# A change to a kernel

A Trainium2 kernel in Tile. Each change is traced through the code before it is run; then its result is given, and at the end why.

## The inputs

From the reference program:

~~~python
D_MODEL = 1024
BATCH = 1
SEQ = 256
DEPTH = 1
PLE_DIM = 256
HEAD_DIM = 64
D_MIX = D_MODEL
SB_HEADS = D_MIX // 2 // HEAD_DIM
RET_HEADS = D_MIX // 2 // HEAD_DIM
SB_WIDTH = SB_HEADS * HEAD_DIM
RET_WIDTH = RET_HEADS * HEAD_DIM
D_IN = 3 * SB_WIDTH + 4 * RET_WIDTH
Q_BLOCK = 128
RET_CHUNK = 128
ROPE_BASE = 10000.0
N_EXPERTS = 32
TOP_K = 4
D_EXPERT = D_MODEL
SWIGLU_LIMIT = 7.0
SWIGLU_ALPHA = 1.702
MOE_BLOCK = 128
EPS = 1e-6
DEPTH_2 = 2
CHUNK = 64
N_MIXERS = 2
N_LAYERS_A = (DEPTH_2 + 1) // 2
N_LAYERS_B = DEPTH_2 // 2
SGU_BLOCK = 128
SGU_WIDTH = 2 * D_MODEL
SGU_GROUPS = 16
SGU_GROUP_DIM = SGU_WIDTH // SGU_GROUPS
RWKV_HEAD_DIM = 64
RWKV_HEADS = D_MODEL // RWKV_HEAD_DIM
DECAY_LORA = 64
AAA_LORA = 64
MV_LORA = 32
GATE_LORA = 128
FFN_HIDDEN = 4 * D_MODEL
RMS_EPS = 1e-6
LN_EPS = 1e-5
GN_EPS = 64e-5
_drawn_inputs = setup_inputs
def setup_inputs(seed=0):
    out = dict(first_inputs(seed))
    for name, value in second_inputs(seed + 1).items():
        if name != "x":
            out[name + "_2"] = value
    return out
def setup_inputs(seed=0):
    import zlib
    import numpy as np
    out = dict(_drawn_inputs(seed))
    spreads = {}
    factors = {'sb_q_gain': 3.634,
     'sb_k_gain': 2.885,
     'b_up_gate': 5.627,
     'b_down': 6.476,
     'g_ple_norm': 8.0,
     'sgu_b_in_2': 6.988,
     'sgu_ln_g_2': 5.258,
     'sgu_ln_b_2': 8.0,
     'rwkv_w_lora_a_2': 8.0,
     'rwkv_w_lora_b_2': 8.0,
     'rwkv_a0_2': 7.311,
     'rwkv_k_k_2': 29.043,
     'rwkv_k_a_2': 5.419,
     'rwkv_ln_g_2': 6.317,
     'rwkv_ln_b_2': 28.106}
    for name, (base, spread) in spreads.items():
        noise = np.random.default_rng([zlib.crc32(name.encode()), seed]).standard_normal(out[name].shape)
        drawn = base * np.exp(spread * noise) if base else spread * noise
        out[name] = __import__('jax').numpy.asarray(drawn.astype(out[name].dtype))
    for name, factor in factors.items():
        out[name] = (out[name] * factor).astype(out[name].dtype)
    return out
~~~

## The kernel

This version passes the check below. Parts that the changes do not touch are left out, as marked.

~~~python
from contextlib import ExitStack
from itertools import chain
import numpy as np
import concourse.bass as bass
import concourse.tile as tile
from concourse import mybir
F32 = mybir.dt.float32
F32R = mybir.dt.float32r
BF16 = mybir.dt.bfloat16
I32 = mybir.dt.int32
U32 = mybir.dt.uint32
AF = mybir.ActivationFunctionType
ALU = mybir.AluOpType
AX = mybir.AxisListType
S = 256
D = 1024
KD = D // 128
# ... lines 18 to 24 left out
LOOK = 2
# ... lines 26 to 81 left out
    strict, incl, one = q[:, None] < q[None, :], q[:, None] <= q[None, :], np.ones((64, 64))
# ... lines 83 to 95 left out
    out, at = {}, 0
# ... lines 97 to 107 left out
class Net:
    def __init__(self, tc, ctx, a):
# ... lines 110 to 113 left out
        self.small = ctx.enter_context(tc.tile_pool(name="small", bufs=2))
# ... lines 115 to 159 left out
    def get(self):
        _, v, room = self.live.pop(0)
# ... lines 162 to 174 left out
    def split(self, src, pool, tag, bufs, engine=None):
        shape = [128] + list(src.shape[1:])
        hi = pool.tile(shape, F32R, tag=tag + "h", name=tag + "h", bufs=bufs)
        lo = pool.tile(shape, F32R, tag=tag + "l", name=tag + "l", bufs=bufs)
        return self.split_to(src, hi, lo, engine)
    def split_to(self, src, hi, lo, engine=None):
        nc = self.nc
        nc.scalar.activation(out=hi, in_=src, func=AF.Copy)
        (engine or nc.vector).tensor_tensor(lo, src, hi.bitcast(F32), op=ALU.subtract)
        return hi, lo
    def fill(self, engine=None):
        while self.gp and len(self.grans) < LOOK and self.live and self.live[0][0] in "TW":
            self.fill_one(engine)
    def fill_one(self, engine=None, parts=1):
        shape = self.next_half().shape
        hi, lo = (self.gp.tile(list(shape), F32R, tag=t, name=t, bufs=LOOK + 1) for t in ("gh", "gl"))
        self.fill_to(hi, lo, engine, parts)
    def next_half(self):
        kind, w, _ = self.live[0]
# ... lines 194 to 197 left out
    def fill_to(self, hi, lo, engine=None, parts=1):
# ... lines 199 to 215 left out
    def granules(self, ctx, side="right"):
        if self.gp:
            return
        self.gp = ctx.enter_context(self.tc.tile_pool(name="gran", bufs=1, side=side))
# ... lines 220 to 224 left out
    def mm3(self, out, stat, mov, first, last):
        mm = self.nc.tensor.matmul
        mm(out, stat[0], mov[0], start=first, stop=False)
        mm(out, stat[0], mov[1], start=False, stop=False)
        mm(out, stat[1], mov[0], start=False, stop=last)
    def bank(self, tag, bufs, shape=(128, 512)):
        return self.ps.tile(list(shape), F32, tag=tag, name=tag, bufs=bufs)
    def acc(self):
        return self.bank("acc", 4)
# ... lines 234 to 248 left out
    def col(self, name):
        o, n = self.coff[name]
        return self.ct[:, o : o + n]
# ... lines 252 to 254 left out
    def load_tables(self, n, pool, engine=None, more=0):
        at, width = offsets([(name, v.shape[1]) for name, v in const_tables()[n].items()])
        t = pool.tile([128, width + more], F32, name=f"tab{n}")
        (engine or self.nc.scalar).dma_start(out=t, in_=self.a[f"consts{n}"])
# ... lines 259 to 261 left out
    def tab(self, name):
        return self.tabs[name]
# ... lines 264 to 289 left out
    def factors(self, rs=None, rstd=None):
# ... lines 291 to 293 left out
            rs = self.small.tile([128, NT], F32, tag="rs", name="rs")
# ... lines 295 to 318 left out
    def turn(self, x, n):
        banks = [self.ms(), self.ms()] if n else [self.tp(), self.tp()]
# ... lines 321 to 326 left out
    def turned(self, banks, n, evac, between=None):
# ... lines 328 to 334 left out
    def halves_T(self, x, evac, between=None):
        banks, self.ahead = self.ahead or self.turn(x, 0), None
# ... lines 337 to 340 left out
        def late(meanwhile=lambda: None):
            banks = self.turn(x, 1)
# ... lines 343 to 345 left out
    def to_T3(self, x, gain, pool, between=None):
        nc = self.nc
        hi = pool.tile([128, KD, S], F32R, tag="xTh", name="xTh")
        lo = pool.tile([128, KD, S], F32R, tag="xTl", name="xTl")
# ... lines 350 to 353 left out
    def proj_T(self, get, nk, finish, begun=None, then=None, by_token=False):
        pp = {(t, c): self.acc() for c in range(2) for t in range(NT)}
# ... lines 356 to 379 left out
    def chunk_T(self, x, after={}):
        pp = [self.acc() for t in range(NT)]
# ... lines 382 to 390 left out
    def chunk_W(self, x, finish, after={}):
        pp = [self.acc() for m in range(4)]
        for k0 in range(0, KD, 4):
            for m0 in range(0, 4, 2):
                w = self.gran()
                order = [(m, kk) for m in range(2) for kk in range(4)] if k0 else [(m, kk) for kk in range(4) for m in range(2)]
                for m, kk in order:
                    k = k0 + kk
                    self.mm3(pp[m0 + m][:, :S], [v[:, kk, m * 128 : (m + 1) * 128] for v in w], [v[:, k] for v in x], k == 0, k == KD - 1)
                if k0:
                    for m in range(2):
                        finish(m0 + m, pp[m0 + m][:, :S])
                n = k0 // 2 + m0 // 2
                if n in after:
                    after[n]()
    def chunk_raw(self, x, finish, after={}):
        pp = [self.acc() for m in range(4)]
        for k0 in range(0, KD, 4):
            w = self.get()
            for m0 in range(0, 4, 2):
                order = [(m, kk) for m in range(2) for kk in range(4)] if k0 else [(m, kk) for kk in range(4) for m in range(2)]
                for m, kk in order:
                    k, ms = k0 + kk, slice((m0 + m) * 128, (m0 + m + 1) * 128)
                    self.nc.tensor.matmul(pp[m0 + m][:, :S], w[:, kk, ms], x[:, k], start=k == 0, stop=k == KD - 1)
                if m0:
                    self.free()
                if k0:
                    for m in range(2):
                        finish(m0 + m, pp[m0 + m][:, :S])
                n = k0 // 2 + m0 // 2
# ... lines 421 to 448 left out
    def mixers(self, x, xs, room, begin, moe_consts):
        with ExitStack() as ctx, ExitStack() as early:
            self.granules(ctx, "left")
            mr = ctx.enter_context(self.tc.tile_pool(name="mxr", bufs=1))
            mp = early.enter_context(self.tc.tile_pool(name="mx", bufs=1, side="right"))
            def done():
                early.close()
                self.extend(room.enter_context(self.tc.tile_pool(name="more", bufs=1, side="right")), MORE)
# ... lines 457 to 463 left out
    def rope_tables(self, mp, pos_i, rope):
# ... lines 465 to 469 left out
        for t in range(NT):
            nc.vector.tensor_scalar(ang[:, 0, t], self.tab("inv_freq"), pos[:, t : t + 1], None, op0=ALU.mult)
# ... lines 472 to 491 left out
        for nm, gname in (("rq", "rq_gain"), ("rk", "rk_gain")):
            tab = mp.tile([128, 2, NT, 64], F32, name="rope" + nm)
            for half in range(2):
                for i in range(2):
                    src = half if i == 0 else 1 - half
                    g = self.row(gname)[:, src * 32 : src * 32 + 32].unsqueeze(1).to_broadcast([128, NT, 32])
                    nc.vector.scalar_tensor_tensor(
                        tab[:, i, :, half * 32 : half * 32 + 32], sc[:, 1 - i], -1.0 if i and not half else 1.0, g, op0=ALU.mult, op1=ALU.mult
                    )
            rope[nm] = tab
            yield
    def _mixers(self, x, xs, mp, mr, done, begin, moe_consts):
        nc = self.nc
        H, HD = 8, 64
        ident = self.tab("ident")
# ... lines 507 to 513 left out
        nc.vector.tensor_scalar(sbq, self.col("sbq"), 0.125, None, op0=ALU.mult)
        self.load_rows()
        pos_i = self.load_positions(mp)
        xT, late = self.to_T3(x, self.col("g_mix"), mr, lambda: self.fill_one(parts=2))
        rgT = mr.tile([128, 4, S], F32, name="rgT")
        raws, psum, T, V, rope = {}, {}, {}, {}, {}
        def chunk(nm):
            pp = psum[nm] = [self.acc() for t in range(NT)]
# ... lines 522 to 528 left out
        def heads(nm):
# ... lines 530 to 532 left out
            for t in range(NT):
# ... lines 534 to 536 left out
                nc.scalar.activation(out=flat(raw[:, t]), in_=pp[t], func=AF.Copy, scale=rs_x[:, t : t + 1])
# ... lines 538 to 540 left out
            if nm[0] == "r":
                nc.vector.tensor_tensor(rs, rs, self.tab(nm + "_dec"), op=ALU.mult)
# ... lines 543 to 545 left out
            if nm[0] == "r":
                rot = mp.tile([128, NT, H, HD], F32, name="rot", tag="raw", bufs=3)
                tab = [rope[nm][:, i].unsqueeze(2).to_broadcast([128, NT, H, HD]) for i in range(2)]
                for t in range(NT):
                    tmp = mp.tile([128, H, HD], F32, name="tmp", tag="sq", bufs=3)
                    for half in range(2):
                        o, i = slice(half * 32, half * 32 + 32), slice(32 - half * 32, 64 - half * 32)
                        nc.gpsimd.tensor_tensor(tmp[:, :, o], raw[:, t, :, i], tab[1][:, t, :, o], op=ALU.mult)
                    nc.vector.tensor_tensor(rot[:, t], raw[:, t], tab[0][:, t], op=ALU.mult)
# ... lines 555 to 560 left out
        def heads_T(nm):
            raw = raws[nm]
            out = T[nm] = qT if nm[1] == "q" else mp.tile([128, 4, S], F32, name="kT", tag="kT")
            for pr in range(0, 4, 2):
# ... lines 565 to 569 left out
                if nm[1] == "q":
                    for h in range(2):
                        hs = slice(64 * h, 64 * h + 64)
                        o = out[hs, pr : pr + 2, h]
                        nc.scalar.activation(out=o, in_=p3[hs], func=AF.Copy, scale=sbq[hs] if nm == "aq" else 1.0)
                else:
                    nc.scalar.activation(out=out[:, pr : pr + 2], in_=p3, func=AF.Copy, scale=self.col("sbk") if nm == "ak" else 1.0)
                yield
        def values(nm):
            v = V[nm] = mp.tile([128, NT, 576], F32, name=nm)
            nc.gpsimd.memset(v[:, :, 512:], 0.0)
            for t in range(NT):
                nc.scalar.activation(out=v[:, t, :512], in_=psum[nm][t], func=AF.Copy, scale=rs_x[:, t : t + 1])
# ... lines 583 to 591 left out
        def sb_scores():
            for h in range(H):
                nc.vector.tensor_tensor(z[:, h], scores("a", h), self.tab("sbneg"), op=ALU.add)
# ... lines 595 to 597 left out
        def softplus():
# ... lines 599 to 601 left out
            for zf, sf in parts:
                nc.scalar.activation(out=sf, in_=sf, func=AF.Ln, bias=1.0)
                nc.vector.scalar_tensor_tensor(sf, zf, 0.0, sf, op0=ALU.max, op1=ALU.add)
                yield
        def sb_weights(h0):
            for h in range(h0, h0 + 4):
                p = self.ms()
                s = sp[h // 4][:, h % 4]
                nc.tensor.matmul(p[:, :384], self.tab("ge"), s, start=True, stop=False)
                nc.tensor.matmul(p[:, 128:256], self.tab("ones"), s[:, 256:384], start=False, stop=True)
# ... lines 612 to 614 left out
        def sb_values(pr0):
            av = V["av"]
            for pr in (pr0, pr0 + 1):
# ... lines 618 to 625 left out
                nc.scalar.activation(out=catT[:, pr], in_=p[:, :256], func=AF.Copy)
                yield
        def ret_scores(i):
            s = scs[i] = mp.tile([128, 4, 384], F32, name=f"scs{i}", tag=f"sp{i}")
            for h in range(4):
                nc.vector.tensor_tensor(s[:, h], scores("r", 4 * i + h), self.tab("retmask"), op=ALU.mult)
                yield
        def ret_values(t):
            for h0 in range(0, H, 4):
# ... lines 635 to 645 left out
                nc.scalar.activation(out=yb[:, t, h0 : h0 + 4], in_=p.rearrange("p (j d) -> p j d", j=4)[:, :, :64], func=AF.Copy)
                yield
        def gate(rsb):
            pp = [self.acc() for m in range(4)]
            for k0 in range(0, KD, 4):
                for m0 in range(0, 4, 2):
                    w = self.gran()
                    for m in range(m0, m0 + 2):
                        for kk in range(4):
                            k = k0 + kk
                            self.mm3(
                                pp[m][:, :S], [v[:, kk, (m - m0) * 128 : (m - m0 + 1) * 128] for v in w], [v[:, k] for v in xT],
# ... lines 658 to 662 left out
        def normed(t, engine=nc.vector):
# ... lines 664 to 677 left out
        def yb_T():
            for pr in range(0, 4, 2):
# ... lines 680 to 683 left out
                for j in range(2):
                    o = catT[:, 4 + pr + j]
                    nc.scalar.activation(
                        out=o, in_=pt[:, j * S : (j + 1) * S], func=AF.Identity, scale=self.col("gn_g")[:, pr + j : pr + j + 1],
                        bias=self.col("gn_b")[:, pr + j : pr + j + 1],
# ... lines 689 to 721 left out
        after = normed(1, nc.gpsimd)
# ... lines 723 to 735 left out
    def route(self, x, mp, tp_):
        nc = self.nc
        hT = tp_.tile([128, KD, S], F32, name="mhT", tag="mhT")
        rs = mp.tile([128, NT], F32, name="mrs")
# ... lines 740 to 746 left out
        sums = tp_.tile([128, NT], F32, name="sums")
        hot = tp_.tile([128, NT, 4, EXP], F32, name="hot")
        wr = self.wr.rearrange("p k e -> p (k e)")
        banks = [self.acc() for t in range(NT)]
        def evac(k, p):
            g = self.col("g_ffn")[:, k : k + 1]
            if k % 2:
                nc.scalar.activation(out=hT[:, k], in_=p, func=AF.Copy, scale=g)
            else:
                nc.vector.tensor_scalar(hT[:, k], p, g, None, op0=ALU.mult)
        def logits(t, n):
            for k in range(4 * n, 4 * n + 4):
                nc.tensor.matmul(
                    banks[t][:, :128], hT[:, k, t * 128 : (t + 1) * 128], wr[:, k * EXP : k * EXP + 128], start=k == 0, stop=k == KD - 1
# ... lines 761 to 764 left out
        iota = self.tab("iota")[:, :EXP].unsqueeze(1).to_broadcast([128, 4, EXP])
        def chosen(t):
            logits(t, 1)
            nc.vector.scalar_tensor_tensor(lg[:, t], banks[t][:, :EXP], rs[:, t : t + 1], self.row("b_router"), op0=ALU.mult, op1=ALU.add)
# ... lines 769 to 776 left out
        self.expert_biases(tp_.tile([128, NT, D], F32, name="bias", tag="mhT"))
# ... lines 778 to 801 left out
    def down_biases(self, x, gates, pool):
# ... lines 803 to 805 left out
        for t in range(NT):
            nc.tensor.transpose(p[:EXP, t * 128 : (t + 1) * 128], gates[:, t], self.tab("ident"))
        nc.scalar.activation(out=gT, in_=p[:EXP, :S], func=AF.Copy)
# ... lines 809 to 816 left out
    def moe_consts(self, res):
# ... lines 818 to 823 left out
        nc.gpsimd.tensor_copy(self.lt16, self.tab("lt"))
# ... lines 825 to 827 left out
        nc.gpsimd.tensor_copy(self.sel16, self.tab("sel")[:96])
# ... lines 829 to 844 left out
    def onehot(self, slots, rs, engine=None):
        o = self.ma.tile([128, NT, 2, CAP], F32, name="oh", tag="oh")
        for i, (rank, e) in enumerate(slots):
            for t in range(NT):
                (engine or self.nc.gpsimd).tensor_scalar(
                    o[:, t, i], self.tab("slot"), rank[:, t, e : e + 1], rs[:, t : t + 1], op0=ALU.is_equal, op1=ALU.mult
                )
        return o.rearrange("p t i s -> p t (i s)")
    def gated_onehot(self, slots, gates, engine=None):
        g = self.ma.tile([128, NT, 2, CAP], F32, name="go", tag="go")
        for i, (rank, e) in enumerate(slots):
            for t in range(NT):
                (engine or self.nc.gpsimd).tensor_scalar(
                    g[:, t, i], self.tab("slot"), rank[:, t, e : e + 1], gates[:, t, e : e + 1], op0=ALU.is_equal, op1=ALU.mult
# ... lines 859 to 866 left out
    def gained(self, c, p, xeT):
        nc = self.nc
        k = 4 * c
        g = self.col("g_ffn")[:, k : k + 4]
# ... lines 871 to 881 left out
    def gather_late(self, o, xs, xeT):
        banks = [self.ms() for _ in range(2)]
        for c, p in enumerate(banks):
            self.gathered(c, p, o, xs)
            yield
        for c, p in enumerate(banks):
            self.gained(c, p, xeT)
    def gate_T(self, go, goT):
        nc = self.nc
        p = self.tp()
        for t in range(NT):
            nc.tensor.transpose(p[:, t * 128 : (t + 1) * 128], go[:, t], self.tab("ident"))
        nc.scalar.activation(out=goT, in_=p[:, :S], func=AF.Copy)
# ... lines 895 to 897 left out
    def up(self, sel, xeT, pieces, between=(), behind=None, at=None, gap=()):
        nc = self.nc
        between = iter(between)
        banks = [self.acc() for _ in range(4)]
        for k in range(KD):
            w = next(pieces)
            for n, p in enumerate(banks):
# ... lines 905 to 910 left out
            elif k == at:
                for _ in between:
                    pass
        for _ in between:
# ... lines 915 to 918 left out
        for n, p in enumerate(banks):
# ... lines 920 to 925 left out
        def gated(c):
            g, l = (self.mp.tile([128, 256], F32, name=t, tag=t, bufs=2) for t in "gl")
            o = h[:, c : c + 256]
            half = slice(c % 512, c % 512 + 256)
            nc.vector.tensor_scalar(g, banks[c // 512][:, half], 7.0, None, op0=ALU.min)
            nc.scalar.activation(out=o, in_=g, func=AF.Sigmoid, scale=1.702)
            yield
            nc.vector.tensor_scalar(l, banks[2 + c // 512][:, half], 7.0, -7.0, op0=ALU.min, op1=ALU.max)
# ... lines 934 to 938 left out
        def turned(k, n):
            p = self.tp()
            for j in range(n):
                nc.tensor.transpose(p[:, j * 128 : (j + 1) * 128], hs[:, (k + j) // 2, (k + j) % 2], self.tab("ident"))
            nc.scalar.activation(out=hT[:, k : k + n].rearrange("p j s -> p (j s)"), in_=p[:, : n * 128], func=AF.Copy)
# ... lines 944 to 955 left out
        for _ in gap:
            pass
        return hT, {2: lambda: turned(4, 4)}
    def down(self, h, pieces):
        nc = self.nc
        hT, rest = h
        banks = [self.acc() for _ in range(2)]
        for k in range(KD):
# ... lines 964 to 967 left out
            for c, p in enumerate(banks):
# ... lines 969 to 975 left out
        for c, p in enumerate(banks):
            nc.scalar.activation(out=y[:, c * 512 : (c + 1) * 512], in_=p, func=AF.Copy)
        return y
    def down_last(self, x, h, pieces, goT):
# ... lines 980 to 982 left out
        more = self.combine(x, y, goT)
        for c in range(2):
            p = self.acc()
# ... lines 986 to 1001 left out
            if not c:
                nc.scalar.activation(out=o, in_=p, func=AF.Copy)
        next(pieces)
        self.later(lambda: nc.scalar.activation(out=o, in_=p, func=AF.Copy))
        self.later(lambda: self.fill_one(parts=2))
        for _ in range(2):
# ... lines 1008 to 1017 left out
    def moe(self, x, xs, room, opened, aside={}):
        nc, tc, a = self.nc, self.tc, self.a
        with ExitStack() as c:
# ... lines 1021 to 1026 left out
            m0 = first.enter_context(tc.tile_pool(name="moe0", bufs=1))
            steps = self.route(x, m1, m0)
# ... lines 1029 to 1034 left out
            self.up_biases(m1, m0)
            def behind():
                first.close()
                self.mp = ctx.enter_context(tc.tile_pool(name="moe", bufs=1))
# ... lines 1039 to 1043 left out
            for e in range(0, EXP, 2):
                between = [more] if e else [(None,), gather, self.down_biases(x, gates, m0), self.gate_T(go, goT)]
                gap = ()
                if e == MIDDLE:
                    for _ in more:
# ... lines 1049 to 1069 left out
    def pair_pieces(self, last):
# ... lines 1071 to 1079 left out
        if last:
            for _ in range(8):
# ... lines 1082 to 1085 left out
    def overflow(self, x, xs, rank, gates, rs):
        nc, tc, a = self.nc, self.tc, self.a
        most = nc.values_load(self.most, min_val=0, max_val=S)
        with tc.If(most > CAP):
            with tc.tile_pool(name="ovf", bufs=1) as op, tc.For_i(0, EXP, 1) as e:
# ... lines 1091 to 1109 left out
                for base in range(CAP, S, 2 * CAP):
# ... lines 1111 to 1118 left out
                    for _ in chain(self.gather(self.onehot(slots, rs), xs, xeT), self.gate_T(self.gated_onehot(slots, ge), goT)):
                        pass
                    for _ in self.combine(x, self.down(self.up([se, se], xeT, ps), ps), goT):
                        pass
    def ple_ahead(self, pool):
        nc, tc, a = self.nc, self.tc, self.a
        self.pe = pool.tile([128, NT, D], F32, name="pe")
        with tc.tile_pool(name="plea", bufs=1) as pp:
# ... lines 1127 to 1129 left out
            for k in range(2):
                for t in range(NT):
                    nc.tensor.transpose(pt[:, (k * NT + t) * 128 :][:, :128], p[:, t, k * 128 : (k + 1) * 128], self.tab("ident"))
# ... lines 1133 to 1144 left out
    def ple(self, x):
        nc, tc, a = self.nc, self.tc, self.a
        with ExitStack() as ctx:
            xT, late = self.to_T3(x, self.col("g_ple"), self.xp)
# ... lines 1149 to 1152 left out
            def finish(t, c, b):
                cs = slice(c * 512, (c + 1) * 512)
                o = gate[:, t, cs]
                nc.scalar.activation(out=o, in_=b, func=AF.Sigmoid, scale=rs[:, t : t + 1])
# ... lines 1157 to 1198 left out
    def sgu_consts(self, res):
# ... lines 1200 to 1202 left out
        with tc.tile_pool(name="sguw", bufs=1) as sp:
# ... lines 1204 to 1211 left out
            for g in range(0, 16, 4):
                p = self.tp()
                for j in range(4):
                    nc.tensor.transpose(p[:, j * 128 : (j + 1) * 128], ws[:, g + j], self.tab("ident"))
                nc.vector.tensor_copy(flat(self.wsT, g), p)
            for g in range(0, 16, 4):
                p = self.ms()
                nc.tensor.matmul(p[0:1], self.tab("ones")[:, 0:1], flat(self.wsT, g), start=True, stop=True)
                nc.scalar.activation(out=flat(rhs[0:1], g), in_=p[0:1], func=AF.Copy)
            for g in range(0, 16, 4):
# ... lines 1222 to 1224 left out
                nc.scalar.activation(out=flat(self.se, g), in_=p, func=AF.Copy)
# ... lines 1226 to 1231 left out
    def sgu(self, x):
        nc, tc, a = self.nc, self.tc, self.a
        with ExitStack() as ctx:
            sp = ctx.enter_context(tc.tile_pool(name="sgu", bufs=1))
            self.granules(ctx)
            xT, late = self.to_T3(x, self.col("nmix")[:, 0:8], self.xp)
            self.fill()
            rs = self.small.tile([128, NT], F32, tag="rs", name="rs")
# ... lines 1240 to 1252 left out
            for c in range(4):
# ... lines 1254 to 1257 left out
                after = {1 + 2 * t: lambda c=c, t=t, p=p: values(c, t, p) for t, p in enumerate(pp)}
# ... lines 1259 to 1269 left out
            def finish(n):
                def f(m, p):
# ... lines 1272 to 1274 left out
                    nc.scalar.activation(out=u[:, m], in_=z, func=AF.Gelu, bias=self.col("sgu_bu")[:, m : m + 1])
# ... lines 1276 to 1278 left out
            def gated(g):
# ... lines 1280 to 1283 left out
                nc.vector.scalar_tensor_tensor(
                    s, p[:, :S].rearrange("p (t i) -> p t i", t=NT), self.col("sgu_g")[:, g : g + 1],
# ... lines 1286 to 1301 left out
    def _rwkv(self, x, rp, gc, ctx):
        nc, tc, a = self.nc, self.tc, self.a
        NCH, C, HP = 4, 64, 8
        ident = self.tab("ident")
        small, col = self.small, self.col
        mm = nc.tensor.matmul
# ... lines 1308 to 1311 left out
        self.load_tables(2, rp, nc.sync)
        sel = self.tab("sel64")
        ar = rp.tile([128, 2, HP, S], F32, name="ar")
        kz = rp.tile([128, 16, 3, C], F32, name="kz", tag="kz")
        sg = rp.tile([128, S], F32, name="sg")
        pc = rp.tile([128, HP, NCH], F32, name="pc")
        bon = rp.tile([128, NCH, 8], F32, name="bon")
        bonus = rp.tile([128, HP, 2], F32, name="bonus")
        ka1 = rp.tile([128, HP], F32, name="ka1")
        kk, r = ar[:, 0], ar[:, 1]
        kzm = kz.rearrange("p (m c) b t -> p m c b t", c=NCH)
        k2 = lambda m, n=None: kzm[:, m % 4 if n is None else slice(m % 4, m % 4 + n), :, 2 * (m // 4)]
        by_c = lambda v: v.rearrange("p (c t) -> p c t", c=NCH)
        keyed = lambda m, c: kz[:, m % 4 * NCH + c, m // 4 : m // 4 + 2].rearrange("p b t -> p (b t)")
        tiles = [self.scratch() for _ in range(7)]
        view = lambda t: t.rearrange("p (m s) -> p m s", m=HP)
        kka, pinv, cum = (view(t) for t in tiles[:3])
        xk, xr, xv = (view(t) for t in tiles[3:6])
        rm2 = right.enter_context(tc.tile_pool(name="rm2", bufs=1, side="right"))
        rm = left.enter_context(tc.tile_pool(name="rm", bufs=1))
        self.load_tables(3, rm, nc.sync)
        la = rm.tile([128, KD, 128], F32, name="la")
# ... lines 1334 to 1340 stand in the diff
        for o, wa, wb in ((0, "rwkv_w_lora_a_2", "rwkv_w_lora_b_2"), (64, "rwkv_a_lora_a_2", "rwkv_a_lora_b_2")):
            nc.sync.dma_start(out=la[:, :, o : o + 64], in_=a[wa][0].rearrange("(k p) n -> p k n", p=128))
            nc.sync.dma_start(out=lb[o : o + 64], in_=a[wb][0])
        nc.sync.dma_start(out=gla, in_=a["rwkv_g_lora_a_2"][0].rearrange("(k p) n -> p k n", p=128))
        nc.gpsimd.memset(hT[:, :, 0:1], 0.0)
        mu = col("mu")
        rs = self.factors()
        xn = tiles[2].rearrange("p (t d) -> p t d", t=NT)
        for n in range(2):
            ns = slice(n * 512, n * 512 + 512)
            for t in range(NT):
                nc.vector.tensor_scalar(xn[:, t, ns], x[:, t, ns], rs[:, t : t + 1], None, op0=ALU.mult)
        def mixed(i, k, o):
            nc.vector.scalar_tensor_tensor(o[:, k], xx[:, k], mu[:, i * 8 + k : i * 8 + k + 1], hT[:, k, 1:], op0=ALU.mult, op1=ALU.add)
        def evac(k, p):
            nc.scalar.activation(out=hT[:, k, 1:], in_=p, func=AF.Copy, scale=col("nmix")[:, 8 + k : 9 + k])
            nc.gpsimd.tensor_tensor(xx[:, k], hT[:, k, :S], hT[:, k, 1:], op=ALU.subtract)
            if k > 0:
                mixed(1, k - 1, xk)
        banks = [self.turn(xn, n) for n in range(2)]
        for n in range(2):
            self.turned(banks[n], n, evac)
        mixed(1, KD - 1, xk)
        nc.gpsimd.tensor_copy(kz[:, :, 1], sel.unsqueeze(1).to_broadcast([128, 16, C]))
        nc.vector.tensor_scalar(ka1, col("k_a"), -1.0, 1.0, op0=ALU.mult, op1=ALU.add)
# ... lines 1366 to 1372 stand in the diff
                    lam[:, :, o : o + 64], la[:, :, o : o + 64], mu[:, i * 8 : i * 8 + 8].unsqueeze(2).to_broadcast([128, KD, 64]), op=ALU.mult
                )
        def gate_mix(k):
            nc.scalar.activation(out=xg[:, k], in_=xx[:, k], func=AF.Copy, scale=mu[:, 40 + k : 41 + k])
            nc.gpsimd.tensor_tensor(xg[:, k], xg[:, k], hT[:, k, 1:], op=ALU.add)
        def lora_a():
            p = self.ms()
            for k in range(KD):
                mm(p[:, :S], la[:, k], hT[:, k, 1:], start=k == 0, stop=False)
# ... lines 1382 to 1395 stand in the diff
                mm(p[:, :S], gla[:, k], xg[:, k], start=k == 0, stop=k == KD - 1)
            normalize(6)
            nc.scalar.activation(out=sg, in_=p[:, :S], func=AF.Sigmoid)
        def decays(m0):
            e5 = float(np.exp(-0.5))
            cf, pf = (v[:, m0 : m0 + 4].rearrange("p m s -> p (m s)") for v in (cum, pinv))
            nc.scalar.activation(out=pf, in_=cf, func=AF.Exp, scale=e5)
            nc.scalar.activation(out=cf, in_=cf, func=AF.Exp, scale=-e5)
            nc.gpsimd.tensor_copy(pc[:, m0 : m0 + 4], cum[:, m0 : m0 + 4].rearrange("p m (c t) -> p m c t", c=NCH)[:, :, :, C - 1])
        squares = {}
        def key(m, p):
            if m % 2 == 0:
                squares[m] = rm2.tile([128, 2, S], F32, name="sqk", tag="sqk", bufs=4)
            nc.scalar.activation(out=kk[:, m], in_=p, func=AF.Copy, scale=col("k_k")[:, m : m + 1])
            nc.scalar.activation(out=squares[m - m % 2][:, m % 2], in_=p, func=AF.Square, scale=col("k_k")[:, m : m + 1])
            nc.scalar.activation(out=k2(m), in_=by_c(p), func=AF.Copy)
        def normalize(m):
            q = self.tp()
            mm(q, self.tab("bones"), squares[m].rearrange("p a s -> p (a s)"), start=True, stop=True)
            n = rm2.tile([128, 2, S], F32, name="nrm", tag="nrm", bufs=2)
            nf = n.rearrange("p a s -> p (a s)")
            nc.scalar.activation(out=nf, in_=q, func=AF.Sqrt)
# ... lines 1418 to 1420 left out
        def adapt(m):
            f = small.tile([128, S], F32, tag="junk", name="kf", bufs=1) if m % 2 else rb.tile([128, S], F32, tag="kf", name="kf")
            if m < 4:
                nc.vector.tensor_scalar(f, kka[:, m], col("k_a")[:, m : m + 1], ka1[:, m : m + 1], op0=ALU.mult, op1=ALU.add)
            else:
                nc.scalar.activation(out=f, in_=kka[:, m], func=AF.Identity, scale=col("k_a")[:, m : m + 1], bias=ka1[:, m : m + 1])
            nc.vector.tensor_tensor(k2(m), k2(m), by_c(f), op=ALU.mult)
        def keys(m):
            if m >= 4:
                adapt(m)
            nc.vector.tensor_tensor(k2(m), k2(m), by_c(pinv[:, m]), op=ALU.mult)
            (nc.vector if m > 4 else nc.gpsimd).tensor_tensor(kka[:, m], kka[:, m], kk[:, m], op=ALU.mult)
            o, before = (v[:, m].rearrange("p (c t) -> p c t", c=NCH) for v in (kk, cum))
            nc.gpsimd.tensor_tensor(o[:, :, 1:], o[:, :, 1:], before[:, :, : C - 1], op=ALU.mult)
        def recept(m, p):
            nc.vector.tensor_tensor(r[:, m], p, cum[:, m], op=ALU.mult)
        def half(n, f):
            return lambda m, p: f(4 * n + m, p)
        def each(f, *args):
            for v in args:
                f(v)
        def mix_r(i):
            each(lambda k: mixed(0, k, xr), 2 * i, 2 * i + 1)
        self.chunk_raw(xk, half(0, key), {0: lambda: mix_r(0), 1: lambda: (mix_r(1), scaled_lora()), 2: lambda: mix_r(2), 3: lambda: mix_r(3)})
        lora_a()
        self.chunk_raw(
            xk, half(1, key),
            {
                i: lambda i=i: (each(gate_mix, *range(3 * i, min(3 * i + 3, KD))), each(lambda k: mixed(2, k, xv), 2 * i, 2 * i + 1), i == 1 and normalize(2))
                for i in range(4)
            },
        )
# ... lines 1453 to 1459 stand in the diff
        E = rb.tile([128, NCH, HP, 128], F32, name="E")
        bB = rb.tile([128, NCH - 1, HP, 128], F32, name="bB")
        blk = [rb.tile([128, HP, 2, C], F32, name=f"blk{i}") for i in range(4)]
        heads = lambda t, m: t[:, m].rearrange("p h s -> p (h s)")
        def carry(c):
            dpc = rb.tile([128, HP, 128], F32, name="dpc", tag="dpc")
            nc.gpsimd.tensor_tensor(
                dpc, ident.unsqueeze(1).to_broadcast([128, HP, 128]), pc[:, :, c : c + 1].to_broadcast([128, HP, 128]), op=ALU.mult
            )
            return dpc
        def inputs_b(c):
            cs, bb = slice(c * C, (c + 1) * C), blk[c]
            for h in range(2):
                hs = slice(64 * h, 64 * h + 64)
                (nc.vector if c < 2 else nc.gpsimd).tensor_tensor(bb[hs, :, h], kka[hs, :, cs], pinv[hs, :, cs], op=ALU.mult)
        def inputs_a(c):
            cs, ba = slice(c * C, (c + 1) * C), blk[c]
            for h in range(2):
                hs = slice(64 * h, 64 * h + 64)
                nc.scalar.activation(out=ba[hs, :, h], in_=kk[hs, :, cs], func=AF.Copy)
        def scores(c):
            cs, bb = slice(c * C, (c + 1) * C), blk[c]
            for m0 in range(0, HP, 4):
                q = self.acc()
                for j in range(4):
                    mm(q[:, j * 128 : (j + 1) * 128], heads(bb, m0 + j), ar[:, :, m0 + j, cs], start=True, stop=True)
                nc.vector.tensor_tensor(
                    E[:, c, m0 : m0 + 4], q.rearrange("p (j x) -> p j x", j=4),
                    self.tab("m_st").unsqueeze(1).to_broadcast([128, 4, 128]), op=ALU.mult,
                )
        def outgoing(c, dpc):
            for m0 in range(0, HP, 4):
                q = self.acc()
                for j in range(4):
                    mm(q[:, j * 128 : (j + 1) * 128], heads(blk[c], m0 + j), dpc[:, m0 + j], start=True, stop=True)
                nc.scalar.activation(out=bB[:, c, m0 : m0 + 4], in_=q.rearrange("p (j x) -> p j x", j=4), func=AF.Copy)
        def right_sides(c):
            ba = blk[c]
            for g in range(2):
                q = self.tp()
                for j in range(4):
                    mm(q[:, j * 128 : (j + 1) * 128], heads(ba, 4 * g + j), keyed(4 * g + j, c), start=True, stop=True)
                Rg = R[c // 2][:, 4 * g : 4 * g + 4, c % 2]
                nc.scalar.activation(out=Rg, in_=q.rearrange("p (j x) -> p j x", j=4), func=AF.Copy)
            if c < 2:
                masked(c)
        def masked(c):
            for g in range(2):
                Rg = R[c // 2][:, 4 * g : 4 * g + 4, c % 2]
                nc.gpsimd.tensor_tensor(Rg, Rg, self.tab(f"m_r{g}").unsqueeze(1).to_broadcast([128, 4, 128]), op=ALU.mult)
        def clear(i):
            nc.gpsimd.memset(blk[i], 0.0)
        def carry_early(c):
            t = rb.tile([128, HP, 128], F32, name="dpc", tag="dpc")
            for m in range(HP):
                nc.scalar.activation(out=t[:, m], in_=ident, func=AF.Copy, scale=pc[:, m, c : c + 1])
# ... lines 1516 to 1527 left out
        R = [t.rearrange("p (n c x) -> p n c x", n=HP, c=2) for t in self.renew(2)]
# ... lines 1529 to 1538 left out
        bL = rb2.tile([128, HP, 2, C], F32, name="bL")
        tmp = rb.tile([128, 256], F32, tag="kf", name="itmp")
        nc.gpsimd.memset(tiles[2][:, 1024:], 0.0)
        def inverses():
# ... lines 1543 to 1547 left out
            for qs in (slice(32, 64), slice(96, 128)):
# ... lines 1549 to 1561 left out
            for c0, c1 in ((0, 1), (1, NCH)):
                for q in range(4):
                    qs, ns = slice(32 * q, 32 * q + 32), slice(c0 * HP, c1 * HP)
                    o, v = bG[qs, ns, 32 * q : 32 * q + 32], T[qs, ns]
                    if q % 2:
                        nc.scalar.activation(out=o, in_=v, func=AF.Copy)
# ... lines 1568 to 1580 left out
        def gate_b(c):
            q = self.ms()
            for g in range(2):
                mm(q[g * 64 : g * 64 + 64], sg[:, c * C : (c + 1) * C], glb[:, g * 512 : (g + 1) * 512], start=True, stop=True)
            nc.scalar.activation(out=G[:, c], in_=q, func=AF.Copy)
# ... lines 1586 to 1590 left out
        def factors(i):
            f = rk[i]
            for j in range(2):
                for t in range(NT):
                    o = t * 16 + (2 * i + j) * 2
                    mm(pb[:, o : o + 2], f[:, j, t * 128 : (t + 1) * 128], bonus[:, 2 * i + j], start=True, stop=True)
# ... lines 1597 to 1605 left out
        def inputs(c):
            cs = slice(c * C, (c + 1) * C)
            br, be = blk[c % 2], blk[2 + c % 2]
            copy = nc.vector.tensor_copy if c else lambda out, in_: nc.scalar.activation(out=out, in_=in_, func=AF.Copy)
            for h in range(2):
                hs, h3 = slice(64 * h, 64 * h + 64), slice(64 * h, 64 * h + 32)
                copy(out=bL[h3, :, h, 32:64], in_=E[h3, c, :, 32:64])
            for h in range(2):
                hs = slice(64 * h, 64 * h + 64)
                copy(out=be[hs, :, h], in_=E[hs, c, :, 64:128])
                nc.scalar.activation(out=br[hs, :, h], in_=r[hs, :, cs], func=AF.Copy)
        inputs(0)
        dpc0 = carry_early(0)
        pv = [[self.acc() for g in range(2)] for t in range(NT)]
        def values():
            for k in range(KD):
# ... lines 1622 to 1624 left out
                for t in range(NT):
                    for g in range(2):
                        mm(
# ... lines 1628 to 1640 left out
        def values_out():
            for c in range(NCH):
                cs = slice(c % 2 * 64, c % 2 * 64 + 64)
                for g in range(2):
                    gs = slice(64 * g, 64 * g + 64)
                    nc.scalar.activation(out=vx[g][gs, c], in_=pv[c // 2][g][cs], func=AF.Copy)
# ... lines 1647 to 1650 left out
        for i, src in enumerate(("rwkv_ln_g_2", "rwkv_ln_b_2")):
# ... lines 1652 to 1656 left out
        def gated(c):
            for g in range(2):
                gs = slice(64 * g, 64 * g + 64)
# ... lines 1660 to 1670 left out
        def maps(c):
# ... lines 1672 to 1675 left out
            def solve(g):
                q = self.acc() if c else self.tp()
                for j in range(4):
                    m = 4 * g + j
                    mm(q[:, j * 128 : (j + 1) * 128], bG[:, c * HP + m], R[c // 2][:, m, c % 2], start=True, stop=True)
                U[g] = rc.tile([128, 4, 128], F32, name="U", tag="U", bufs=2)
                nc.scalar.activation(out=U[g], in_=q.rearrange("p (j x) -> p j x", j=4), func=AF.Copy)
            def update(g):
                Rg = R[c // 2][:, 4 * g : 4 * g + 4, c % 2]
                q = self.acc() if c else self.ms()
                for j in range(4):
                    mm(q[:, j * 128 : (j + 1) * 128], heads(bL, 4 * g + j), U[g][:, j], start=True, stop=True)
                nc.vector.tensor_tensor(Rg, q.rearrange("p (j x) -> p j x", j=4), Rg, op=ALU.subtract)
            def total(g, j0):
                if j0 == 0:
                    M3[c, g] = rc.tile([128, 4, 2, 2, C], F32, name="M3", tag="M3", bufs=4)
                q = self.acc()
                for j in range(2):
                    m = 4 * g + j0 + j
                    for half in range(1 if last else 2):
                        o = q[:, j * 256 + half * 128 :][:, :128]
                        m1, m2 = (dpc[:, m], bB[:, c, m]) if half else (heads(br, m), heads(be, m))
                        mm(o, keyed(m, c), m1, start=True, stop=False)
                        mm(o, U[g][:, j0 + j], m2, start=False, stop=True)
                q5 = q.rearrange("p (j x h t) -> p j x h t", j=2, x=2, h=2)
                o = M3[c, g]
                for j in range(2):
                    nc.vector.tensor_tensor(
                        o[:, j0 + j, :, g], q5[:, j, 0], self.tab(f"m_y{g}").unsqueeze(1).to_broadcast([128, 2, C]), op=ALU.mult
                    )
                    if not last:
                        nc.scalar.activation(out=o[:, j0 + j, :, 1 - g], in_=q5[:, j, 1], func=AF.Copy)
# ... lines 1708 to 1715 left out
        def recur(c):
            for j0 in (0, 2):
                for g in range(2):
                    ty, tk = slice(64 * g, 64 * g + 64), slice(64 - 64 * g, 128 - 64 * g)
                    q = self.ms()
                    for j in range(4):
# ... lines 1722 to 1725 left out
                        if c < NCH - 1:
                            mm(o, st.rearrange("p x t -> p (x t)"), mv, start=True, stop=True)
                        else:
                            mm(o[ty], st[:, g], mv, start=True, stop=True)
# ... lines 1730 to 1733 left out
                    nc.scalar.activation(out=f4(Y[ty, c]), in_=q4[ty], func=AF.Copy)
                    yield
        def normed(c, engine=nc.vector):
# ... lines 1737 to 1754 left out
        def turned(c):
# ... lines 1756 to 1759 left out
            for g in range(2):
                nc.scalar.activation(out=yT[:, 4 * g : 4 * g + 4, c * C : (c + 1) * C], in_=p4[:, g], func=AF.Copy)
# ... lines 1762 to 1769 left out
        for _ in range(2):
            next(first)
        for _ in range(4):
# ... lines 1773 to 1786 left out
        before = normed(c - 1, engine=nc.gpsimd)
# ... lines 1788 to 1794 left out
        def operand(k, t, engine=None):
            ts = slice(t * 128, t * 128 + 128)
# ... lines 1797 to 1805 left out
        w = [self.grans.pop(0) for _ in range(ahead)]
# ... lines 1807 to 1821 left out
    def together(self, *streams):
        steps = []
        for j, (n, _, *first) in enumerate(streams):
            first = first[0] if first else 0
            steps += [(first + (1 - first) * i / n, j) for i in range(n)]
        for _, j in sorted(steps):
# ... lines 1828 to 1831 left out
    def final(self, x, scale, out):
# ... lines 1833 to 1836 left out
        rs = self.small.tile([128, NT], F32, tag="rs", name="rs")
        e = self.small.tile([128, 1], F32, tag="sqrt", name="e")
        nc.gpsimd.memset(e, -0.5)
        def scaled(t, c, engine):
            o = x[:, t, c * 512 : (c + 1) * 512]
            if engine is nc.scalar:
                engine.activation(out=o, in_=o, func=AF.Copy, scale=rs[:, t : t + 1])
# ... lines 1844 to 1848 left out
        def finish(t, c, p):
            cs = slice(c * 512, (c + 1) * 512)
# ... lines 1851 to 1875 left out
def raw(pieces):
    return [("raw", ap) for _, ap in pieces]
# ... lines 1878 to 1915 left out
def network(tc, a, out):
    with ExitStack() as ctx, tc.manual_schedule():
        net = Net(tc, ctx, a)
        x = net.res.tile([128, NT, D], F32, name="x")
        def load_x(c):
            cs = slice(c * 512, (c + 1) * 512)
# ... lines 1922 to 1925 left out
        with ExitStack() as gc:
            with ExitStack() as c:
# ... lines 1928 to 1940 left out
                net.ffn(x, net.col("nffn")[:, 0:8])
            net.rwkv(x, gc)
            with tc.tile_pool(name="fin", bufs=1) as fp:
                net.final_gain(fp)
                net.ffn(x, net.col("nffn")[:, 8:16], lambda x, scale: net.final(x, scale, out))
# ... lines 1946 to 1960 left out
~~~

## The check

Each version is built for the chip and then run in the instruction-level simulator with its race detector on. The run must end, and the outputs must be finite and agree with the reference within bounds. A version can fail by a data race, a semaphore race, a deadlock, NaN or inf, wrong values, a read of memory that it has not written, or a refusal by the build. The simulator fills memory that was never written with NaN and refuses most reads of bytes that still belong to an earlier tile. Tile gives a tile its slot at its first write; tiles of one tag take their slots in the order in which the code first writes them, while other ready work may be reordered; a deadlock over slots is found when the kernel is built.

## Change 1, to the kernel above

~~~diff
--- before.py
+++ after.py
@@ -1334,7 +1334,7 @@
         lam = rm.tile([128, KD, 128], F32, name="lam")
         lb = rm.tile([128, D], F32, name="lb")
         gla = rm.tile([128, KD, 128], F32, name="gla")
-        lo = rm.tile([128, 2 * S], F32, name="lo")
+        lo = rm.tile([128, S], F32, name="lo")
         hT = rm.tile([128, KD, S + 1], F32, name="rhT")
         xx = rm.tile([128, KD, S], F32, name="xx")
         xg = rm.tile([128, KD, S], F32, name="xg")
@@ -1366,7 +1366,6 @@
         nc.vector.tensor_tensor(
             bonus, self.tab("bsel").unsqueeze(1).to_broadcast([128, HP, 2]), col("r_k").unsqueeze(2).to_broadcast([128, HP, 2]), op=ALU.mult
         )
-        nc.gpsimd.memset(lo, 0.0)
         def scaled_lora():
             for o, i in ((0, 3), (64, 4)):
                 nc.gpsimd.tensor_tensor(
@@ -1382,14 +1381,19 @@
             normalize(0)
             for k in range(KD):
                 mm(p[:, :S], lam[:, k], xx[:, k], start=False, stop=k == KD - 1)
-            nc.scalar.activation(out=lo[64:128, S:], in_=p[64:128, :S], func=AF.Copy)
-            nc.scalar.activation(out=lo[0:64, :S], in_=p[0:64, :S], func=AF.Tanh)
-        def lora_b(m):
-            p = self.acc()
-            mm(p, lb[:, m * 128 : (m + 1) * 128], lo, start=True, stop=True)
-            nc.scalar.activation(out=cum[:, m], in_=p[:, :S], func=AF.Sigmoid, bias=col("w0")[:, m : m + 1])
-            nc.scalar.activation(out=kka[:, m], in_=p[:, S:], func=AF.Sigmoid, bias=col("a0")[:, m : m + 1])
-            nc.vector.tensor_tensor_scan(cum[:, m], self.tab("reset"), cum[:, m], 0.0, ALU.mult, ALU.add)
+            nc.scalar.activation(out=lo[64:128], in_=p[64:128, :S], func=AF.Copy)
+            nc.scalar.activation(out=lo[0:64], in_=p[0:64, :S], func=AF.Tanh)
+        def lora_b(m0):
+            banks = [self.acc() for _ in range(2)]
+            for j in range(2):
+                for i, p in enumerate(banks):
+                    rs = slice(64 * i, 64 * i + 64)
+                    mm(p[:, j * S : (j + 1) * S], lb[rs, (m0 + j) * 128 : (m0 + j + 1) * 128], lo[rs], start=True, stop=True)
+            for j in range(2):
+                m = m0 + j
+                for o, p, b in zip((cum, kka), banks, ("w0", "a0")):
+                    nc.scalar.activation(out=o[:, m], in_=p[:, j * S : (j + 1) * S], func=AF.Sigmoid, bias=col(b)[:, m : m + 1])
+                nc.vector.tensor_tensor_scan(cum[:, m], self.tab("reset"), cum[:, m], 0.0, ALU.mult, ALU.add)
         def gate_a():
             p = self.ms()
             for k in range(KD):
@@ -1453,7 +1457,7 @@
         normalize(4)
         gate_a()
         right.close()
-        for m in range(HP):
+        for m in range(0, HP, 2):
             lora_b(m)
         left.close()
         rb = left.enter_context(tc.tile_pool(name="rb", bufs=1))
~~~

### Trace

1. The hunks, in the diff's order.
- Hunk 1: `lo` in pool `rm` shrinks from [128, 2*S] = [128, 512] to [128, S] = [128, 256] fp32.
- Hunk 2: `nc.gpsimd.memset(lo, 0.0)` is removed.
- Hunk 3a: in `lora_a` the two ScalarE writes go to `lo[64:128]` (Copy) and `lo[0:64]` (Tanh), both over all 256 columns.
- Hunk 3b: `lora_b(m0)` takes two `acc` tiles (tag "acc", `bufs` 4, [128, 512] fp32, one bank each). It issues four matmuls with K = 64 on partitions 0:64 or 64:128, then four Sigmoids and two scans into `cum` and `kka`.
- Hunk 4: the caller steps m by 2: m0 = 0, 2, 4, 6.

2. Is every byte of `lo` written before it is read, with the memset gone? The writers are `out=lo[64:128], in_=p[64:128, :S]` and `out=lo[0:64], in_=p[0:64, :S]`. Together they cover partitions 0 to 127 and columns 0 to 255, the whole new tile. The readers are `lo[rs]` with rs = 0:64 and 64:128. `lora_a()` is called before the second `chunk_raw`, and `lora_b` after `gate_a()`. The old zeros only filled the off-diagonal blocks `lo[0:64, S:]` and `lo[64:128, :S]`, which no longer exist. No unwritten byte is read.

3. What goes with the removed memset? It was the first write of `lo`, so the slot is now given at the Copy in `lora_a`. `lo` is a single tile under its own name in `rm`, so no other tile competes for that slot. Write-after-read waits against an earlier owner of those bytes attach to the ScalarE writes under Tile's tracking. Its GpSimd neighbours are `tensor_copy(kz[:, :, 1], ...)` before and the `lam` products of `scaled_lora` after. Neither touches `lo`, so neither relied on it. SBUF use drops by 1024 bytes per partition, and no sum is needed.

4. Are the values the same? Old form: `mm(p, lb[:, m*128:(m+1)*128], lo)` contracts over 128 partitions. For columns :S only partitions 0:64 of `lo` were nonzero, giving lb[0:64, m].T @ tanh part, read into `cum` with `w0`. For columns S: only partitions 64:128 were nonzero, giving lb[64:128, m].T @ copy part, read into `kka` with `a0`. New form: i = 0 has rs = 0:64 into `banks[0]`, and i = 1 has rs = 64:128 into `banks[1]`. `zip((cum, kka), banks, ("w0", "a0"))` pairs `cum`, `banks[0]`, "w0" and `kka`, `banks[1]`, "a0". The loads confirm the halves: `lb[o : o + 64]` takes the w-lora at o = 0 and the a-lora at o = 64. The products match term for term, less the added zeros.

5. The loop by hand, with A = `banks[0]`, B = `banks[1]`.
- m0 = 0: j = 0 writes A[:, 0:256] from lb[0:64, 0:128], B[:, 0:256] from lb[64:128, 0:128]. j = 1 writes A[:, 256:512] from lb[0:64, 128:256], B[:, 256:512] from lb[64:128, 128:256]. The readers fill m = 0 from columns 0:256 and m = 1 from 256:512.
- m0 = 2: lb columns 256:384 and 384:512, m = 2, 3.
- m0 = 4: lb columns 512:640 and 640:768, m = 4, 5.
- m0 = 6: lb columns 768:896 and 896:1024, m = 6, 7. The last column is D = 1024, and m + 1 = 8 = HP bounds `col(b)[:, m : m + 1]`.
All eight heads of `cum` and `kka` are written once, each scan after its own Sigmoid into `cum[:, m]`.

6. Does the second `start=True` in a bank spoil the first result? The Trainium skill, "PSUM — Partial Sum Buffer", states that a first matmul clears the written-bits of the whole bank but leaves the data, which ScalarE can still read. Each of the four matmuls has `start=True, stop=True` and nothing accumulates later. So the j = 1 matmul clears bits over A[:, 0:256], whose data stands. Both halves of A and B are written before the Sigmoids read them.

7. Do two row tiles write one bank? This is the main suspicion. The same PSUM page warns that different row tiles must not access one bank at the same time, and that the collision gives an error or wrong sums. Row tile 0 (partitions 0:64) writes only `banks[0]`, and row tile 64 writes only `banks[1]`, because `rs` and `p` both come from `enumerate(banks)`. A and B are two tiles live together, each padded to a bank, so they sit in different banks. The pair of writes into A shares a row tile, likewise for B.
Across trips: a slot reused by a later tile could carry another row tile. Reuse waits on release of the earlier tile, which depends on its Sigmoid readers, and those wait on the matmuls' completion. The earlier write has therefore ended before the next begins. The full-array `acc` users around `lora_b` are separated in the same way. The line `for i, p in enumerate(banks)` closes this.

8. Are the new operands legal? The Trainium skill, "TensorE: Matmul & The Clock Gate", requires the tile position to match the operands' start partitions, at 0, 32, 64 or 96. `lb[rs, ...]` and `lo[rs]` share one `rs`, so both start at 0 or both at 64. K = 64, M = 128, N = 256, output from PSUM partition 0, 1024 bytes inside one bank at offset 0 or 1024. Both operands are fp32 in SBUF with unit steps. The Sigmoids read PSUM on ScalarE with a [128, 1] bias, as ScalarE may. The two writes of `lo` keep equal partition ranges for input and output.

9. Can the `acc` slots deadlock? Each trip holds 2 of 4 slots. The first writes come in order A, B, and all readers follow within the same call. Trip 0 takes two slots, trip 2 the other two, trip 4 waits for trip 0's Sigmoids, trip 6 for trip 2's. Those Sigmoids need only their matmuls, plus release of earlier users of `cum` and `kka`, all earlier in program order. The four `pp` tiles of the preceding `chunk_raw` are read by `key` inside that call. No reader sits behind a write that waits for it.

10. Engine conflicts on the banks: only TensorE writes and ScalarE reads A and B. The scan works on `cum` in SBUF. A Sigmoid on A[:, 0:256] and the matmul into A[:, 256:512] share a bank, but both matmuls precede the reads in program order and Tile serializes same-bank pairs of engines within a tile. The local name `rs` in `lora_b` shadows the outer `rs = self.factors()` only inside the function, and the outer one stays intact.

11. Weighing. No fault was found: `lo` is fully written, the pairing of banks, outputs and biases is right, and slot use stays at two per trip. The riskiest new access is the pair of concurrent row-tiled matmuls into PSUM, closed by `banks = [self.acc() for _ in range(2)]` with one bank per row tile. The forecast is that this version passes.

Verdict before the run: it passes the check (chance of passing: 88 in 100).

### Result

The version passed the check. It also gave the right result on a Trainium2 chip.

## Why change 1 passed

A near version failed with a data race:

~~~text
PsumBankConflict: PSUM bank conflict (core 0): PE WRITE(acc_9892) and the earlier PE WRITE(acc_9892) both use PSUM bank 2, partitions 0-31, and nothing orders them: the earlier instruction is PE instruction #5201 and engine PE is only synchronized with PE instructions through #5190. PSUM collision: two Tensor Engine matmuls from different row tiles (stationary operands at SBUF partitions 0 and 64, tiling mode 64x128) write the same PSUM bank quadrant (partitions 0-127 and 0-127) without ordering. The PE array runs different row tiles of one tiling mode concurrently; on trn2 this is NRT error 1004 (PSUM_COLLISION) at 4 or more fp32 columns per matmul and silently wrong sums at 1-2 columns.
[cut]
~~~

From that version to this one:

~~~diff
--- before.py
+++ after.py
@@ -1384,12 +1384,15 @@
             nc.scalar.activation(out=lo[64:128], in_=p[64:128, :S], func=AF.Copy)
             nc.scalar.activation(out=lo[0:64], in_=p[0:64, :S], func=AF.Tanh)
-        def lora_b(m):
-            p = self.acc()
-            for i in range(2):
-                rs = slice(64 * i, 64 * i + 64)
-                mm(p[:, i * S : (i + 1) * S], lb[rs, m * 128 : (m + 1) * 128], lo[rs], start=True, stop=True)
-            nc.scalar.activation(out=cum[:, m], in_=p[:, :S], func=AF.Sigmoid, bias=col("w0")[:, m : m + 1])
-            nc.scalar.activation(out=kka[:, m], in_=p[:, S:], func=AF.Sigmoid, bias=col("a0")[:, m : m + 1])
-            nc.vector.tensor_tensor_scan(cum[:, m], self.tab("reset"), cum[:, m], 0.0, ALU.mult, ALU.add)
+        def lora_b(m0):
+            banks = [self.acc() for _ in range(2)]
+            for j in range(2):
+                for i, p in enumerate(banks):
+                    rs = slice(64 * i, 64 * i + 64)
+                    mm(p[:, j * S : (j + 1) * S], lb[rs, (m0 + j) * 128 : (m0 + j + 1) * 128], lo[rs], start=True, stop=True)
+            for j in range(2):
+                m = m0 + j
+                for o, p, b in zip((cum, kka), banks, ("w0", "a0")):
+                    nc.scalar.activation(out=o[:, m], in_=p[:, j * S : (j + 1) * S], func=AF.Sigmoid, bias=col(b)[:, m : m + 1])
+                nc.vector.tensor_tensor_scan(cum[:, m], self.tab("reset"), cum[:, m], 0.0, ALU.mult, ALU.add)
         def gate_a():
             p = self.ms()
@@ -1455,5 +1458,5 @@
         gate_a()
         right.close()
-        for m in range(HP):
+        for m in range(0, HP, 2):
             lora_b(m)
         left.close()
~~~

The change could most easily have broken at the new K = 64 matmuls in `lora_b`, whose operands `lb[rs, ...]` and `lo[rs]` start at partition 0 or 64 and so form two row tiles. The deciding rule stands in the Trainium skill, "PSUM — Partial Sum Buffer", and in the message alike: different row tiles of one tiling mode run concurrently and must not write one bank quadrant without ordering.

The near version took one tile, `p = self.acc()`, and looped `for i in range(2)` with `rs` changing while the output stayed in `p[:, i * S : (i + 1) * S]`. Both row tiles wrote one bank on disjoint columns. The message matches: two PE writes of `acc_9892`, bank 2, stationary operands at partitions 0 and 64, tiling mode 64x128. Each matmul has 256 columns, well above the 4 at which the message gives error 1004; no chip run of that version is shown.

This version takes `banks = [self.acc() for _ in range(2)]`, and `for i, p in enumerate(banks)` fixes both `rs` and `p` from one `i`. A bank's two column halves now come from head pairs `m0` and `m0 + 1` of the same row tile. The kernel before the change was safe because its single matmul contracted over all 128 partitions of the zeroed `lo`.

The trace in hindsight. Step 7 decided it: it asked whether two row tiles write one bank and closed the question on `for i, p in enumerate(banks)`, the line the near version lacks. Step 5 misnames one count: `m` runs over `HP` = 8 blocks of 128 columns, each a pair of the 16 heads of width 64, not over eight heads.

Step 9's slot order takes the four `acc` slots as free on entry to `lora_b`, and step 7 takes the `acc` users around `lora_b` as separated by release; parts of `chunk_raw` and other `acc` users are left out, so that rested partly on unprinted lines. The pass settles it: no deadlock at build, no bank conflict on slot reuse. The chip run settles step 6, the second `start=True` leaving the first half's data intact, and step 8, operands starting at partition 64.

To carry over. When a 128-partition matmul is split into matmuls whose operands start at different partitions, such as 0 and 64, check that each row tile writes its own PSUM tile. Disjoint columns of one bank do not keep two row tiles apart.
